# A change to a kernel

A Trainium2 kernel in Tile. Each change is traced through the code before it is run; then its result is given, and at the end why.

## The reference

~~~python
import jax, jax.numpy as jnp
from jax import lax
import numpy as np
D_MODEL = 1024
BATCH = 1
SEQ = 1024
DEPTH = 2
N_MIXERS = 2
N_A_LAYERS = (DEPTH + 1) // 2
N_B_LAYERS = DEPTH // 2
HGRN_EXPAND = 128
HGRN_HEADS = D_MODEL // HGRN_EXPAND
HGRN_HEAD_K = HGRN_EXPAND
HGRN_HEAD_V = D_MODEL // HGRN_HEADS
HGRN_CHUNK = 32
CONV_WIDTH = 31
D_FF = 4 * D_MODEL
DEEPNORM_ALPHA = (2.0 * DEPTH) ** 0.25
DEEPNORM_BETA = (8.0 * DEPTH) ** -0.25
LN_EPS = 1e-5
RMS_EPS = 1e-6
GATE_EPS = 1e-6
kernel_name = "hgrn2_conformer_interleaved_deepnorm"
def layer_norm(x, g, b):
    x32 = x.astype(jnp.float32)
    mu = jnp.mean(x32, axis=-1, keepdims=True)
    var = jnp.mean(jnp.square(x32 - mu), axis=-1, keepdims=True)
    y = (x32 - mu) * lax.rsqrt(var + LN_EPS) * g.astype(jnp.float32) + b.astype(jnp.float32)
    return y.astype(x.dtype)
def chunkwise_gated_recurrence(q, k, v, b):
    C = q.shape[-2]
    causal = jnp.tril(jnp.ones((C, C), dtype=bool))[:, :, None]
    def step(S, inp):
        qc, kc, vc, bc = inp
        diff = bc[..., :, None, :] - bc[..., None, :, :]
        decay = jnp.where(causal, jnp.exp(jnp.where(causal, diff, 0.0)), 0.0)
        scores = jnp.einsum('bhtd,bhsd,bhtsd->bhts', qc, kc, decay)
        o = (jnp.einsum('bhts,bhsv->bhtv', scores, vc)
             + jnp.einsum('bhtd,bhdv->bhtv', qc * jnp.exp(bc), S))
        b_last = bc[..., -1:, :]
        S = (jnp.exp(b_last)[..., 0, :, None] * S
             + jnp.einsum('bhsd,bhsv->bhdv', kc * jnp.exp(b_last - bc), vc))
        return S, o
    S0 = jnp.zeros(q.shape[1:3] + (q.shape[-1], v.shape[-1]), jnp.float32)
    _, o = lax.scan(step, S0, (q, k, v, b))
    return o
def hgrn2_mixer(h, w_in, lb, norm_g, w_out):
    B_, S_, D = h.shape
    H, dk, dv, C = HGRN_HEADS, HGRN_HEAD_K, HGRN_HEAD_V, HGRN_CHUNK
    nC = S_ // C
    proj = h @ w_in
    q, fz, v, g = jnp.split(proj, 4, axis=-1)
    q = jax.nn.silu(q.astype(jnp.float32))
    lb32 = lb.astype(jnp.float32)
    f = lb32 + (1.0 - lb32) * jax.nn.sigmoid(fz.astype(jnp.float32))
    log_f = jnp.log(jnp.maximum(f, GATE_EPS))
    k = 1.0 - f
    def to_chunks(t, d):
        return t.astype(jnp.float32).reshape(B_, nC, C, H, d).transpose(1, 0, 3, 2, 4)
    qc, kc, vc = to_chunks(q, dk), to_chunks(k, dk), to_chunks(v, dv)
    bc = jnp.cumsum(to_chunks(log_f, dk), axis=-2)
    o = chunkwise_gated_recurrence(qc, kc, vc, bc)
    o = o.transpose(1, 0, 3, 2, 4).reshape(B_, S_, H, dv)
    o = o * lax.rsqrt(jnp.mean(jnp.square(o), axis=-1, keepdims=True) + RMS_EPS)
    o = o * norm_g.astype(jnp.float32).reshape(H, dv)
    o = o.reshape(B_, S_, D) * jax.nn.silu(g.astype(jnp.float32))
    return o.astype(h.dtype) @ w_out
def conformer_conv_mixer(h, w_pw1, b_pw1, w_dw, b_dw, ln_g, ln_b, w_pw2, b_pw2):
    u = h @ w_pw1 + b_pw1
    a, gate = jnp.split(u, 2, axis=-1)
    u = a * jax.nn.sigmoid(gate)
    u = lax.conv_general_dilated(
        u, w_dw[:, None, :].astype(u.dtype), window_strides=(1,), padding=[(CONV_WIDTH - 1, 0)],
        dimension_numbers=('NWC', 'WIO', 'NWC'), feature_group_count=D_MODEL) + b_dw
    u = jax.nn.silu(layer_norm(u, ln_g, ln_b))
    return u @ w_pw2 + b_pw2
def setup_inputs(seed: int = 0) -> dict:
    key = jax.random.key(seed)
    ks = jax.random.split(key, 20)
    D, F, K = D_MODEL, D_FF, CONV_WIDTH
    beta = DEEPNORM_BETA
    def nrm(k, shape, scale):
        return jax.random.normal(k, shape, jnp.float32) * scale
    x = nrm(ks[0], (BATCH, SEQ, D), 1.0)
    ln_mix_g = 1.0 + nrm(ks[1], (DEPTH, D), 0.02)
    ln_mix_b = nrm(ks[2], (DEPTH, D), 0.02)
    ln_ffn_g = 1.0 + nrm(ks[3], (DEPTH, D), 0.02)
    ln_ffn_b = nrm(ks[4], (DEPTH, D), 0.02)
    ffn_w1 = nrm(ks[5], (DEPTH, D, F), D ** -0.5 * beta)
    ffn_w2 = nrm(ks[6], (DEPTH, F, D), F ** -0.5 * beta)
    col_scale = jnp.concatenate([jnp.ones((2 * D,), jnp.float32), jnp.full((D,), beta, jnp.float32),
                                 jnp.ones((D,), jnp.float32)])
    a_w_in = nrm(ks[7], (N_A_LAYERS, D, 4 * D), D ** -0.5) * col_scale
    a_lb_logits = nrm(ks[8], (N_A_LAYERS, D), 0.5)
    a_norm_g = 1.0 + nrm(ks[9], (N_A_LAYERS, D), 0.02)
    a_w_out = nrm(ks[10], (N_A_LAYERS, D, D), D ** -0.5 * beta)
    b_w_pw1 = nrm(ks[11], (N_B_LAYERS, D, 2 * D), D ** -0.5)
    b_b_pw1 = nrm(ks[12], (N_B_LAYERS, 2 * D), 0.02)
    b_w_dw = nrm(ks[13], (N_B_LAYERS, K, D), K ** -0.5)
    b_b_dw = nrm(ks[14], (N_B_LAYERS, D), 0.02)
    b_ln_g = 1.0 + nrm(ks[15], (N_B_LAYERS, D), 0.02)
    b_ln_b = nrm(ks[16], (N_B_LAYERS, D), 0.02)
    b_w_pw2 = nrm(ks[17], (N_B_LAYERS, D, D), D ** -0.5 * beta)
    b_b_pw2 = nrm(ks[18], (N_B_LAYERS, D), 0.02)
    return {"x": x, "ln_mix_g": ln_mix_g, "ln_mix_b": ln_mix_b, "ln_ffn_g": ln_ffn_g, "ln_ffn_b": ln_ffn_b,
            "ffn_w1": ffn_w1, "ffn_w2": ffn_w2,
            "a_w_in": a_w_in, "a_lb_logits": a_lb_logits, "a_norm_g": a_norm_g, "a_w_out": a_w_out,
            "b_w_pw1": b_w_pw1, "b_b_pw1": b_b_pw1, "b_w_dw": b_w_dw, "b_b_dw": b_b_dw,
            "b_ln_g": b_ln_g, "b_ln_b": b_ln_b, "b_w_pw2": b_w_pw2, "b_b_pw2": b_b_pw2}
def reference(x, ln_mix_g, ln_mix_b, ln_ffn_g, ln_ffn_b, ffn_w1, ffn_w2,
              a_w_in, a_lb_logits, a_norm_g, a_w_out,
              b_w_pw1, b_b_pw1, b_w_dw, b_b_dw, b_ln_g, b_ln_b, b_w_pw2, b_b_pw2):
    lb_soft = jax.nn.softmax(a_lb_logits.astype(jnp.float32), axis=0)
    lb_all = jnp.cumsum(lb_soft, axis=0) - lb_soft[0]
    for i in range(DEPTH):
        j = i // N_MIXERS
        if i % N_MIXERS == 0:
            mix = hgrn2_mixer(x, a_w_in[j], lb_all[j], a_norm_g[j], a_w_out[j])
        else:
            mix = conformer_conv_mixer(x, b_w_pw1[j], b_b_pw1[j], b_w_dw[j], b_b_dw[j],
                                       b_ln_g[j], b_ln_b[j], b_w_pw2[j], b_b_pw2[j])
        x = layer_norm(DEEPNORM_ALPHA * x + mix, ln_mix_g[i], ln_mix_b[i])
        ff = jnp.square(jax.nn.relu(x @ ffn_w1[i])) @ ffn_w2[i]
        x = layer_norm(DEEPNORM_ALPHA * x + ff, ln_ffn_g[i], ln_ffn_b[i])
    return x
_drawn_inputs = setup_inputs
def setup_inputs(seed=0):
    import zlib
    import numpy as np
    out = dict(_drawn_inputs(seed))
    spreads = {}
    factors = {'a_norm_g': 8.0,
     'b_b_pw1': 8.0,
     'b_b_dw': 7.133,
     'b_ln_g': 8.0,
     'b_ln_b': 8.0,
     'b_b_pw2': 4.16}
    for name, (base, spread) in spreads.items():
        noise = np.random.default_rng([zlib.crc32(name.encode()), seed]).standard_normal(out[name].shape)
        drawn = base * np.exp(spread * noise) if base else spread * noise
        out[name] = __import__('jax').numpy.asarray(drawn.astype(out[name].dtype))
    for name, factor in factors.items():
        out[name] = (out[name] * factor).astype(out[name].dtype)
    return out
~~~

## The kernel

This version passes the check below. Parts that the changes do not touch are left out, as marked.

~~~python
from contextlib import ExitStack
from math import prod
import concourse.bass as bass
import concourse.tile as tile
from concourse import mybir
from concourse.masks import make_identity
F32 = mybir.dt.float32
F32R = mybir.dt.float32r
I32 = mybir.dt.int32
AF = mybir.ActivationFunctionType
ALU = mybir.AluOpType
PSUM = bass.MemoryType.PSUM
P = 128
D = 1024
S = 1024
KB = D // P
H = 8
HT = 512
NTB = HT // P
TAPS = 31
PAD = TAPS - 1
NFC = 8
ALPHA = 4.0 ** 0.25
LN_EPS = 1e-5
RMS_EPS = 1e-6
GATE_EPS = 1e-6
QSCALE = 2.0**-30
NRM, LB, BPW1, BDW, CLG, CLB, TAP = 0, 8, 16, 32, 40, 48, 56
NPAR = TAP + KB * TAPS
KBYTES = 220
PAIRS = [("q", 0), ("q", 1), ("q", 2), ("q", 3), ("g", 0), ("q", 4), ("q", 5), ("g", 1), ("q", 6), ("q", 7), ("g", 2), ("g", 3)]
NPOOL = 12
SEQ = "P00 P01 P02 P03 P04 P05 P06 P07 P10 P11 P12 P13 N0 P14 F0 P15 S0 P16 P17 UA0 UA1 UA2 UA3 UA4 N1 UA5 F1 UA6 S1 UA7 UB0 UB1 UB2 UB3 UB4 UB5 UB6 UB7"
ORDER = (1, 2, 6, 5, 7, 3, 4)
class Ring:
    def __init__(self, views):
        self.views, self.at = list(views), 0
    def __call__(self):
        self.at += 1
        return self.views[(self.at - 1) % len(self.views)]
class Slots:
    def __init__(self, nc, vector, slots, raws=None, spare=None, rate=0, when=()):
        self.nc, self.vector, self.slots, self.raws = nc, vector, slots, raws
        self.queue, self.todo, self.behind = [], [], []
        self.spare, self.rate, self.when, self.made = spare, rate, when, 0
    def plan(self, aps):
        self.todo.extend(aps)
    def split(self, slot, raw, c=slice(None)):
        self.nc.scalar.copy(out=slot[:, 0, c], in_=raw[:, c])
        self.vector.tensor_tensor(out=slot[:, 1, c], in0=raw[:, c], in1=slot[:, 0, c].bitcast(F32), op=ALU.subtract)
    def load(self, pieces=1):
        src, slot = self.todo.pop(0), self.slots()
        self.queue.append(slot)
        if isinstance(src, tuple):
            for i in range(2):
                self.nc.sync.dma_start(out=slot[:, i].bitcast(F32), in_=src[i])
            yield
            return
        raw = self.raws() if self.raws else slot[:, 1].bitcast(F32)
        if self.behind:
            self.nc.gpsimd.tensor_copy(out=raw[:, :1], in_=self.behind.pop())
        step = 1024 // pieces
        for i in range(pieces):
            c = slice(i * step, (i + 1) * step)
            self.nc.sync.dma_start(out=raw[:, c], in_=src[:, c])
            self.split(slot, raw, c)
            yield
        self.count(slot)
    def count(self, slot):
        if self.spare:
            self.made += 1
            if self.made in self.when and self.made * self.rate // 8 > (self.made - 1) * self.rate // 8:
                self.spare(slot[:, 1, :1].bitcast(F32))
    def ahead(self, n):
        while self.todo and len(self.queue) < n:
            for _ in self.load():
                pass
    def take(self, n=1):
        self.ahead(n)
        got, self.queue = self.queue[:n], self.queue[n:]
        return got
class Forms(Slots):
# ... lines 83 to 85 left out
    def form(self, raw):
        slot = self.slots()
        self.split(slot, raw)
        self.queue.append(slot)
        self.count(slot)
    def add(self, x, y, out=None):
        out = self.sums() if out is None else out
        self.vector.tensor_tensor(out=out, in0=x, in1=y, op=ALU.add)
        return out
    def unit(self, aps, skip=0):
        a = []
        for ap in aps:
            a.append(self.raws())
            self.nc.sync.dma_start(out=a[-1], in_=ap)
        for x in a[skip:2]:
            self.form(x)
            yield
        s1 = self.add(a[2], a[3])
        s2 = self.add(s1, a[0])
        self.form(s2)
        yield
        self.form(s1)
        yield
        s2 = self.add(s2, a[1], s2)
        self.form(self.add(a[0], a[2], a[2]))
        yield
        self.form(s2)
        yield
        self.form(a[3])
        yield
    def ahead(self, n):
        while self.todo and len(self.queue) < n:
            units = self.todo[0]
            if isinstance(units[0], tuple):
                units = self.todo[0] = [self.unit(*u) for u in units]
            if all([next(u, units) is None for u in units]):
                continue
            self.todo.pop(0)
# ... lines 124 to 133 left out
class Background:
# ... lines 135 to 149 left out
    def step(jobs):
        at = next(jobs[0], jobs)
        if at is jobs:
            jobs.pop(0)
        return at is not WAIT
# ... lines 155 to 161 left out
    def done(self):
# ... lines 163 to 172 left out
def body(ctx, tc, d, out):
    nc = tc.nc
    cst = ctx.enter_context(tc.tile_pool(name="cst", bufs=1))
    stat = ctx.enter_context(tc.tile_pool(name="stat", bufs=4))
    dram = ctx.enter_context(tc.tile_pool(name="dram", bufs=1, space=bass.MemoryType.DRAM))
    space = ctx.enter_context(tc.tile_pool(name="space", bufs=1)).ring(KBYTES * 1024)
    banks = ctx.enter_context(tc.tile_pool(name="ps", bufs=1, space=PSUM)).tile([P, 8, HT], F32, name="ps")
    edge = [0]
    def view(kb, shape, dt=F32, name="t"):
        at, top = int(kb * 1024), KBYTES * 1024
        if at < edge[0]:
            if edge[0] < top:
                space.tile([P, (top - edge[0]) // 4], F32, name="gap")
            edge[0] = 0
        if at > edge[0]:
            space.tile([P, (at - edge[0]) // 4], F32, name="gap")
        edge[0] = at + (prod(shape) + 7) // 8 * 32
        return space.tile([P, *shape], dt, name=name)
# ... lines 191 to 200 left out
    class Room:
        def __init__(self, parts, want):
            self.rings = {}
            parts = [list(p) for p in parts]
            for name, (shape, n, *dt) in sorted(want.items(), key=lambda w: -prod(w[1][0])):
                kb, at = (prod(shape) + 7) // 8 / 32, []
                for _ in range(n):
                    part = next(p for p in parts if p[1] - p[0] >= kb)
                    at.append(part[0])
                    part[0] += kb
                self.rings[name] = ring(at, shape, name, *dt)
        def __call__(self, name):
            return self.rings[name]()
# ... lines 214 to 217 left out
    rings = {"mm": bank((0, 1, 2)), "aux": bank((3, 4))}
# ... lines 219 to 222 left out
    def product(ps, parts, start=True):
        n = len(parts)
        for i, ((lh, ll), (rh, rl)) in enumerate(parts):
# ... lines 226 to 242 left out
    def wide(xt, t, ws):
        return [(two(xt, k, slice(t * P, (t + 1) * P)), two(ws[k // 2], slice((k % 2) * HT, (k % 2 + 1) * HT))) for k in range(KB)]
# ... lines 245 to 249 left out
    ident = cst.tile([P, P], F32, name="ident")
    wide_t, rows = (HT,), (NTB, P)
    XF, VS, VO = {}, {}, {}
    x00, x10, x01, x11, t6 = [view(kb, (4, HT), F32, "xr") for kb in run(112, 5, 8)]
    a0, a1, a2, a3, s7 = [view(kb, (2, 1024), F32, "vr") for kb in run(152, 5, 8)]
    vd = [[dram.tile([P, NTB, HT], F32, name=f"vd{m}{n}") for n in range(2)] for m in range(2)]
    ticks, waiting = [0], []
    def later(n, job):
        if n:
            waiting.append((ticks[0] + n, job))
        else:
            job()
    def tick(n=1):
        for _ in range(n):
            ticks[0] += 1
            for at, job in [w for w in waiting if w[0] <= ticks[0]]:
                waiting.remove((at, job))
                job()
# ... lines 268 to 274 left out
    def block_sums(name, layer, c, after=None, gap=0):
# ... lines 276 to 284 left out
        for i, part in enumerate(parts):
# ... lines 286 to 291 left out
        nc.scalar.copy(out=hi, in_=raw)
# ... lines 293 to 295 left out
    def form_v(i):
        at = {1: (80, 88), 2: (96, 104), 5: (192, 200), 6: (208, 80), 7: (192, 200), 3: (208, 184), 4: (192, 200)}[i]
        VS[i] = [view(kb, (2, 1024), F32R, "vw") for kb in at]
    def outs_v(i):
        VO[i] = [view({1: 64, 6: 144, 5: 112, 4: 136}[i] + 2 * t, wide_t, F32, "vo") for t in range(NTB)]
    def cut_x(i, raw, ks=range(4)):
        if i not in XF:
            form_x(i)
        for k in ks:
            cut(XF[i][:, 0, k], XF[i][:, 1, k], raw[:, k])
    def cut_v(i, raw):
        form_v(i)
        for j in range(2):
            cut(VS[i][j][:, 0], VS[i][j][:, 1], raw[:, j])
# ... lines 310 to 315 left out
    def v_form(i):
        return [[(two(XF[i], k, slice(t * P, (t + 1) * P)), two(VS[i][k // 2], slice((k % 2) * HT, (k % 2 + 1) * HT))) for k in range(4)] for t in range(NTB)]
    def v_out(i, t):
        ps = banks[:, 4 + t] if i in (2, 5, 3) else banks[:, t]
        o = VO[{1: 1, 2: 1, 6: 6, 3: 6, 5: 5, 7: 5, 4: 4}[i]][t]
        if i in (1, 6, 5):
            nc.scalar.copy(out=o, in_=ps)
            return
        if i == 4:
            nc.scalar.activation(o, ps, AF.Copy, scale=-1.0)
        elif i == 7:
            vector.scalar_tensor_tensor(out=o, in0=o, scalar=-1.0, in1=ps, op0=ALU.mult, op1=ALU.subtract)
        else:
            vector.tensor_tensor(out=o, in0=o, in1=ps, op=ALU.add)
        m, n = {2: (0, 0), 3: (0, 1), 7: (1, 1), 4: (1, 0)}[i]
        nc.sync.dma_start(out=vd[m][n][:, t, :], in_=o)
    def v_products(i, jobs=()):
        for t, parts in enumerate(v_form(i)):
            product(banks[:, 4 + t] if i in (2, 5, 3) else banks[:, t], parts, i in (1, 2, 5))
            v_out(i, t)
            if t < len(jobs):
                jobs[t]()
            tick(4)
    early_order = ExitStack()
    early_order.enter_context(tc.manual_schedule(engines={mybir.EngineType.DVE, mybir.EngineType.Activation}))
    for k in range(4):
        nc.sync.dma_start(out=x00[:, k], in_=d["xT"][0, :, k, :])
        nc.sync.dma_start(out=a0[:, k // 2, (k % 2) * HT : (k % 2 + 1) * HT], in_=d["wv"][0, k // 2, :, (k % 2) * HT : (k % 2 + 1) * HT])
    load_x(x10, 0, 4)
# ... lines 345 to 348 left out
    for k in range(4):
        c = slice((k % 2) * HT, (k % 2 + 1) * HT)
        cut(XF[1][:, 0, k], XF[1][:, 1, k], x00[:, k])
        cut(VS[1][k // 2][:, 0, c], VS[1][k // 2][:, 1, c], a0[:, k // 2, c])
    products([banks[:, t] for t in range(NTB)], v_form(1))
    load_x(x01, 1, 0)
    load_v(a2, 1, 0)
    load_v(a3, 1, 2)
    load_x(x11, 1, 4)
# ... lines 358 to 361 left out
    make_identity(nc, ident)
# ... lines 363 to 365 left out
    nc.gpsimd.memset(qs, QSCALE)
    def power_m_half(dst, src, n):
        nc.gpsimd.tensor_tensor(out=dst, in0=src, in1=nhalf[:, :n], op=ALU.pow)
    def add_v(out, x, y):
        for j in range(2):
            vector.tensor_tensor(out=out[:, j], in0=x[:, j], in1=y[:, j], op=ALU.add)
    def sum_v(out, i):
        for j in range(2):
            nc.sync.dma_start(out=out[:, j], in_=vsum[i, j])
    def diff(out, x, y, ks):
        for k in ks:
            vector.tensor_tensor(out=out[:, k], in0=x[:, k], in1=y[:, k], op=ALU.subtract)
    def minus(out, x, y, ks):
        for k in ks:
# ... lines 380 to 404 stand in the diff
    sum_v(s7, 0)
    sum_v(a1, 1)
    lg = par[:, LB : LB + H]
    sm = cst.tile([P, 4, H], F32, name="sm")
    lb, oml, nrm = cst.tile([P, H], F32, name="lb"), cst.tile([P, H], F32, name="oml"), cst.tile([P, H], F32, name="nrm")
    def bounds():
        vector.tensor_tensor(out=sm[:, 0], in0=lg, in1=lg, op=ALU.subtract)
        nc.scalar.activation(sm[:, 1], sm[:, 0], AF.Exp)
        vector.reciprocal(sm[:, 2], sm[:, 1])
        vector.tensor_tensor(out=sm[:, 3], in0=sm[:, 1], in1=sm[:, 2], op=ALU.mult)
# ... lines 415 to 423 stand in the diff
    zd = [dram.tile([P, H, HT], F32, name=f"zd{n}") for n in range(2)]
    fs = ring((152, 156, 128, 132), (2, HT), "fs", F32R)
    free = [view(kb, wide_t, F32, "pr") for kb in run(112, 5, 2)]
    total = view(122, wide_t, F32, "total")
    made, blocks_of, at_block, at_form = [], {}, [0], [0]
    def load_block():
        p, b = divmod(at_block[0], 4)
        if p < len(PAIRS) and free:
            at_block[0] += 1
            raw = blocks_of[p, b] = free.pop(0)
            nc.sync.dma_start(out=raw, in_=d["wp"][p, b])
    def make_form():
        p, i = divmod(at_form[0], 7)
        if p == len(PAIRS):
            return
        at_form[0] += 1
        i, b, s = ORDER[i], [blocks_of.get((p, k)) for k in range(4)], fs()
        hi, lo = s[:, 0], s[:, 1]
        def plus(out, x, y):
            vector.tensor_tensor(out=out, in0=x, in1=y, op=ALU.add)
        if i == 6:
            plus(total, b[0], b[3])
            plus(b[1], b[1], total)
        elif i == 5:
            plus(b[2], b[2], b[3])
        cut(hi, lo, total if i == 6 else b[{1: 0, 2: 1, 5: 2, 7: 0, 3: 1, 4: 3}[i]])
        if i == 2:
            plus(b[0], b[0], b[2])
        made.append(s)
# ... lines 453 to 477 stand in the diff
        mul(Q, Q, F)
        T = p1("T")
# ... lines 480 to 582 stand in the diff
            nc.scalar.activation(sg, t, AF.Sigmoid)
            vector.tensor_tensor(out=out, in0=t, in1=sg, op=ALU.mult)
        else:
            nc.scalar.activation(sg, ps, AF.Sigmoid, scale=-1.0)
            vector.scalar_tensor_tensor(out=out, in0=ps, scalar=-1.0, in1=sg, op0=ALU.mult, op1=ALU.mult)
    def settled(kind, j, m, n, t, ps=None):
        if kind == "g":
            if t is None:
                t = p1("t")
# ... lines 592 to 603 stand in the diff
                nc.scalar.activation(K, ps, AF.Sigmoid, scale=-1.0)
            nc.scalar.activation(K, K, AF.Identity, bias=lb[:, j : j + 1], scale=oml[:, j : j + 1])
    turn_of = {"z": 0, "a": 1, "b": 2}
    def pair_product(p, i, f, st):
        kind, j = PAIRS[p]
        ps = banks[:, st["banks"]["a" if i == 2 else "b" if i in (5, 3) else "z"]]
        for k in range(4):
            (lh, ll), (rh, rl) = two(f, slice(k * P, (k + 1) * P)), two(XF[i], k)
            group = {"skip_group_check": i not in (1, 2, 5)}
            tensor.matmul(ps, lh, rh, start=i in (1, 2, 5) and k == 0, stop=False, **group)
            tensor.matmul(ps, lh, rl, start=False, stop=False, **group)
            tensor.matmul(ps, ll, rh, start=False, stop=k == 3, **group)
            if k < 3:
                slot()
        if i in (1, 6, 5):
            if i == 5:
                gate_some(True)
            st[i] = p1("t")
            nc.scalar.copy(out=st[i], in_=ps)
        elif i == 2:
            vector.tensor_tensor(out=st[1], in0=st[1], in1=ps, op=ALU.add)
            settled(kind, j, 0, 0, st[1])
        elif i == 7:
            vector.scalar_tensor_tensor(out=st[5], in0=st[5], scalar=-1.0, in1=ps, op0=ALU.mult, op1=ALU.subtract)
            settled(kind, j, 1, 1, st[5])
        elif i == 3:
            vector.tensor_tensor(out=st[6], in0=st[6], in1=ps, op=ALU.add)
            settled(kind, j, 0, 1, st[6])
        else:
# ... lines 633 to 654 stand in the diff
        tick()
        pace[0] += pace[1]
        while pace[0] >= 1:
            pace[0] = pace[0] - 1 if step() else 0.0
    def gate_out(h, half):
        u, g = p1("u"), gates.pop((h, half))
        nc.sync.dma_start(out=u, in_=od[h][half])
        def rest():
            mul(u, u, g)
            nc.sync.dma_start(out=zd[half][:, h, :], in_=u)
            stored.add((h, half))
        pending.append(rest)
        later(6, lambda: pending and pending[0] is rest and pending.pop(0)())
    pending, stored = [], set()
    def gate_some(force=False):
        for h, half in sorted(gates):
            if h < H - 2:
                while force and (h, half) not in done:
                    step()
                if (h, half) in done and (force or not pending):
                    while pending:
                        pending.pop(0)()
                    gate_out(h, half)
# ... lines 678 to 684 stand in the diff
    wa.plan([d["wout"][1, i] for i in range(4)])
    def into(half, h, u):
        cut(oT[half][:, 0, h, :], oT[half][:, 1, h, :], u)
    def gated(half, hs):
        for h in hs:
            u = back[0]()
            nc.sync.dma_start(out=u, in_=zd[half][:, h, :])
            into(half, h, u)
    def tail(i):
        if i == 6:
# ... lines 695 to 704 stand in the diff
            gated(0, range(H - 2))
        elif i == 3:
            for half in range(2):
                u, g = back[0](), gates.pop((H - 2, half))
                nc.sync.dma_start(out=u, in_=od[H - 2][half])
                mul(u, u, g)
# ... lines 711 to 717 stand in the diff
        assert (H - 1, half) in done
        u, g = lastly[half], gates.pop((H - 1, half))
        mul(u, u, g)
        into(half, H - 1, u)
    for _ in range(5):
        load_block()
# ... lines 724 to 754 stand in the diff
            if (7 * p + ORDER.index(i)) % 8 == 1 and p < len(PAIRS) - 1:
                block_sums(*to_sum.pop(0), gap=12)
            gate_some()
# ... lines 758 to 774 stand in the diff
    last_head(1)
    tick(100)
    assert not waiting and not pending
    order.close()
    def split(hi, lo, ps, scale=None):
        if scale is None:
            nc.scalar.copy(out=hi, in_=ps)
            vector.tensor_tensor(out=lo, in0=ps, in1=hi.bitcast(F32), op=ALU.subtract)
        else:
            nc.scalar.activation(hi, ps, AF.Copy, scale=scale)
            vector.scalar_tensor_tensor(out=lo, in0=ps, scalar=scale, in1=hi.bitcast(F32), op0=ALU.mult, op1=ALU.subtract)
    def vec(kb, name, layer):
        t = view(kb, (D,), F32, name)
        nc.sync.dma_start(out=t, in_=d[name][layer].partition_broadcast(P))
        return t
    def gain(kb, name, layer):
        return vec(kb, f"{name}_g", layer), vec(kb + 4, f"{name}_b", layer)
    def half_stats(bs, yt, j):
        vector.bn_stats(bs[:, j], yt[:, j * HT : (j + 1) * HT])
    def rstd_of(bs):
        mv = stat.tile([P, 5], F32, tag="mv", name="mv")
        vector.bn_aggr(mv[:, 0:2], bs)
        vector.tensor_scalar(out=mv[:, 2:3], in0=mv[:, 1:2], scalar1=LN_EPS, scalar2=None, op0=ALU.add)
        power_m_half(mv[:, 3:4], mv[:, 2:3], 1)
        return mv
    def moments(yt):
        bs = stat.tile([P, 2, 6], F32, tag="bs", name="bs")
# ... lines 802 to 805 left out
    def act_norm(yt, g, b, junk, behind=None):
        if behind is not None:
            nc.gpsimd.tensor_copy(out=junk[:, :1], in_=behind)
        m = stat.tile([P, 5], F32, tag="mv", name="mv")
        nc.scalar.activation(junk, yt, AF.Copy, accum_out=m[:, 0:1])
        vector.tensor_scalar(out=m[:, 1:2], in0=m[:, 0:1], scalar1=-1.0 / D, scalar2=None, op0=ALU.mult)
        nc.scalar.activation(junk, yt, AF.Square, bias=m[:, 1:2], accum_out=m[:, 2:3])
        vector.tensor_scalar(out=m[:, 3:4], in0=m[:, 2:3], scalar1=1.0 / D, scalar2=LN_EPS, op0=ALU.mult, op1=ALU.add)
        power_m_half(m[:, 4:5], m[:, 3:4], 1)
        vector.scalar_tensor_tensor(out=yt, in0=yt, scalar=m[:, 1:2], in1=g, op0=ALU.add, op1=ALU.mult)
        vector.scalar_tensor_tensor(out=yt, in0=yt, scalar=m[:, 4:5], in1=b, op0=ALU.mult, op1=ALU.add)
    def norm(yt, g, b):
        mu, rs = moments(yt)
        vector.scalar_tensor_tensor(out=yt, in0=yt, scalar=mu, in1=g, op0=ALU.subtract, op1=ALU.mult)
        vector.scalar_tensor_tensor(out=yt, in0=yt, scalar=rs, in1=b, op0=ALU.mult, op1=ALU.add)
    def turn(yt, xt, t, k0, nk):
        for k in range(0, nk, 4):
            pt = aux()
            for j in range(4):
                tensor.transpose(pt[:, j, :], yt[:, (k0 + k + j) * P : (k0 + k + j + 1) * P], ident)
            split(xt[:, 0, k : k + 4, t * P : (t + 1) * P], xt[:, 1, k : k + 4, t * P : (t + 1) * P], pt)
# ... lines 827 to 832 left out
    ahead = [("wpw1", (j, i)) for j in range(KB) for i in (1, 0)] + [("wpw2", (n, k)) for n in range(2) for k in range(4)] + [("w1", (i,)) for i in range(13)]
    def blocks(name, layer, c):
        return [d[name][layer, c, q] for q in range(4)]
    def forms_of(x, out, only=(5, 6, 7, 4)):
        t = {i: out(i) for i in only}
        if 5 in only:
            vector.tensor_tensor(out=t[5], in0=x[0][0], in1=x[0][1], op=ALU.subtract)
            vector.scalar_tensor_tensor(out=t[6], in0=t[5], scalar=-1.0, in1=x[1][1], op0=ALU.mult, op1=ALU.subtract)
        if 7 in only:
            vector.tensor_tensor(out=t[7], in0=x[1][1], in1=x[0][1], op=ALU.subtract)
        if 4 in only:
            vector.scalar_tensor_tensor(out=t[4], in0=t[6], scalar=-1.0, in1=x[1][0], op0=ALU.mult, op1=ALU.subtract)
        return t
    rings["mm"] = bank((0, 1, 2, 5, 6, 7))
    g, b = gain(192, "ln_mix", 0)
    y = [view(160 + 16 * h, (NTB, D), F32, "y") for h in range(2)]
    for half in range(2):
        for t in range(NTB):
            nc.sync.dma_start(out=y[half][:, t], in_=d["x"][half * HT + t * P : half * HT + (t + 1) * P])
    ts, t4s = ring(run(200, 2, 2), wide_t, "t"), ring(run(212, 4, 2), wide_t, "t4")
    early = [Slots(nc, vector, slots((204,), "fw"), raws((0,))), Slots(nc, vector, slots((112, 120), "fw"), raws((96, 100)))]
    early.append(Slots(nc, vector, slots((144,), "fw"), raws((152,))))
    xf = {i: view(kb, (2, 4, HT), F32R, f"x1f{i}") for i, kb in ((6, 0), (5, 16), (3, 32), (1, 64), (2, 80), (7, 96), (4, 128))}
# ... lines 856 to 871 left out
    for half in range(2):
# ... lines 873 to 889 left out
    class Up:
# ... lines 891 to 896 left out
        def put(self, hr, m, n, t, src, scale):
            nc.scalar.activation(t, src, AF.Relu, scale=scale)
            nc.scalar.activation(hr[:, m, n], t, AF.Square)
        def settle(self, c):
            for q in range(2):
                self.first(self.of[c], q)
# ... lines 903 to 905 left out
        def form(self, c, i, f, copies=None, late=False):
            u = self.of.setdefault(c, {})
            for q in range(2):
# ... lines 909 to 920 left out
                else:
# ... lines 922 to 927 left out
                    m, n, scale = {7: (1, 1, -1.0), 3: (0, 1, 1.0)}[i]
# ... lines 929 to 937 left out
    def up_half(layer, c, half, w, st, xt):
        hr = st["hr"]()
        mine = hr if half == 0 else hr[:, :, 1]
        if half == 1:
            nc.sync.dma_start(out=hr[:, :, 0], in_=ha[c].rearrange("p (a n) -> p a n", n=256))
        for j in range(4):
# ... lines 944 to 949 left out
            at = slice(j % 2 * 4 + j // 2, j % 2 * 4 + j // 2 + 3, 2)
# ... lines 951 to 962 left out
    def down_all(y, fw, fh, after, then=None, first=None):
# ... lines 964 to 966 left out
        def one(gi, i, f, h, start=False):
# ... lines 968 to 980 left out
        for i in ORDER:
# ... lines 982 to 991 left out
            if i == 3:
                rings["aux"] = bank((4, 5))
                rows = [lambda gi=gi: after(gi // 2, 2 + gi % 2) for gi in range(4)]
# ... lines 995 to 1012 left out
    def spare(after):
        if not hold:
            return
        slot, raw = hold
        now = stat.tile([P, 2, 4], F32, tag="ss", name="ss")[:, 0, :1]
# ... lines 1018 to 1025 left out
        if ahead:
            name, at = ahead.pop(0)
# ... lines 1028 to 1049 left out
    up.ws = bank((6, 7, 3, 4))
# ... lines 1051 to 1067 left out
        for half in range(2):
# ... lines 1069 to 1147 left out
    def convolve(half, j, u, sums, other):
# ... lines 1149 to 1164 left out
        def back():
            pt = aux()
# ... lines 1167 to 1199 left out
    def finish(half):
        st = sT[half]
        def one(j):
            pt = rings["aux"]()
# ... lines 1204 to 1272 left out
        if (half, t) not in ((1, 0), (1, 1)):
# ... lines 1274 to 1285 left out
def _layout(inputs):
# ... lines 1287 to 1294 left out
    def wide(m):
        return m.reshape(4, 2, P, 2, HT).transpose(3, 0, 2, 1, 4)
# ... lines 1297 to 1340 left out
~~~

## The check

Each version is built for the chip and then run in the instruction-level simulator with its race detector on. The run must end, and the outputs must be finite and agree with the reference within bounds. A version can fail by a data race, a semaphore race, a deadlock, NaN or inf, wrong values, a read of memory that it has not written, or a refusal by the build. The simulator fills memory that was never written with NaN and refuses most reads of bytes that still belong to an earlier tile. Tile gives a tile its slot at its first write; tiles of one tag take their slots in the order in which the code first writes them, while other ready work may be reordered; a deadlock over slots is found when the kernel is built.

## Change 1, to the kernel above

~~~diff
--- before.py
+++ after.py
@@ -380,25 +380,24 @@
             vector.scalar_tensor_tensor(out=out[:, k], in0=x[:, k], scalar=-1.0, in1=y[:, k], op0=ALU.mult, op1=ALU.subtract)
     cut_x(2, x10)
     cut_v(2, a1)
+    diff(x00, x00, x01, (0,))
     for k in range(4):
-        diff(x00, x00, x01, (k,))
+        if k < 3:
+            diff(x00, x00, x01, (k + 1,))
         cut_x(5, x00, (k,))
     add_v(a2, a2, a3)
     for t in range(NTB):
         v_out(1, t)
     cut_v(5, a2)
     def x6(*ks):
-        for k in ks:
-            minus(t6, x00, x11, (k,))
-            cut_x(6, t6, (k,))
+        minus(t6, x00, x11, ks)
+        cut_x(6, t6, ks)
     def x7(*ks):
-        for k in ks:
-            diff(x01, x11, x01, (k,))
-            cut_x(7, x01, (k,))
+        diff(x01, x11, x01, ks)
+        cut_x(7, x01, ks)
     def x4(*ks):
-        for k in ks:
-            minus(x10, t6, x10, (k,))
-            cut_x(4, x10, (k,))
+        minus(x10, t6, x10, ks)
+        cut_x(4, x10, ks)
     v_products(2, [lambda: x6(0, 1), lambda: x6(2, 3), lambda: add_v(a0, a2, a0), lambda: cut_v(6, a0)])
     outs_v(5)
     assert not waiting
@@ -415,9 +414,11 @@
         vector.tensor_tensor(out=lb, in0=sm[:, 3], in1=sm[:, 3], op=ALU.subtract)
         vector.tensor_scalar(out=oml, in0=lb, scalar1=-1.0, scalar2=1.0, op0=ALU.mult, op1=ALU.add)
         vector.tensor_scalar(out=nrm, in0=par[:, NRM : NRM + H], scalar1=1.0 / QSCALE, scalar2=None, op0=ALU.mult)
-    v_products(5, [lambda: x4(0, 1), lambda: x4(2, 3), bounds])
+    v_products(5, [lambda: x7(0, 1), lambda: x7(2, 3)])
+    cut_v(7, s7)
+    x4(0, 1, 2, 3)
     outs_v(6)
-    v_products(6, [lambda: x7(0, 1), lambda: x7(2, 3), lambda: cut_v(7, s7)])
+    v_products(6, [bounds])
     v_products(7, [lambda: cut_x(3, x11, (0, 1)), lambda: cut_x(3, x11, (2, 3)), lambda: cut_v(3, a1)])
     outs_v(4)
     od = [[dram.tile([P, HT], F32, name=f"od{h}{n}") for n in range(2)] for h in range(H)]
@@ -453,25 +454,22 @@
         if i in (5, 7, 3, 4):
             free.append(b[{5: 2, 7: 0, 3: 1, 4: 3}[i]])
             load_block()
-    rps = {"pd": 3, "pe": 4, "pc": 5, "po": 6}
-    def ps1(name):
-        return banks[:, 7, :P] if name == "pst" else banks[:, rps[name]].rearrange("p (a b) -> p a b", a=NTB)
+    level_ps, out_ps = (banks[:, k : k + 2].rearrange("p k (a b) -> p (k a) b", b=P) for k in (3, 5))
+    state_ps = banks[:, 7, :P]
     count = {"at": 0}
     qk, gates, vts = {}, {}, {}
     def mul(o, a, b):
         vector.tensor_tensor(out=o, in0=a, in1=b, op=ALU.mult)
     def cutout(t, at, dims):
         return bass.AP(tensor=t.tensor, offset=t.offset + at, ap=[t.ap[0], *dims])
-    def load_values(i):
-        if i < 2 * H:
-            h, half = divmod(i, 2)
-            vts[i] = view(176, rows, F32, "v") if i == 2 * H - 1 else vs()
-            nc.sync.dma_start(out=vts[i], in_=vd[h // 4][half][:, :, h % 4 * P : (h % 4 + 1) * P])
-    def recurrence(h, half):
-        B = qk[h, half]
+    def load_values(i, at=None):
+        h, half = divmod(i, 2)
+        vts[i] = vs() if at is None else at
+        nc.sync.dma_start(out=vts[i], in_=vd[h // 4][half][:, :, h % 4 * P : (h % 4 + 1) * P])
+    def recurrence(h):
+        B = qk[h]
         Q, K = B[:, 0], B[:, 1]
-        vt = vts.pop(2 * h + half)
-        load_values(2 * h + half + 1)
+        n2 = 2 * HT
         F = p1("f")
         vector.tensor_scalar(out=F, in0=K, scalar1=GATE_EPS, scalar2=None, op0=ALU.max)
         nc.scalar.activation(K, K, AF.Identity, bias=qs, scale=-QSCALE)
@@ -480,103 +478,120 @@
         totals = {1: F}
         at = 0
         for n in (2, 4, 8, 16, 32, 64, 128):
-            totals[n] = T[:, at : at + HT // n]
-            at += HT // n
-        def grow(n):
+            totals[n] = T[:, at : at + n2 // n]
+            at += n2 // n
+        def total(n):
             t = totals[n].rearrange("p (b s) -> p s b", s=2)
             mul(totals[2 * n], t[:, 0], t[:, 1])
-            nb = HT // (2 * n)
-            o = cutout(Q, n, [[HT - n, 2], [2 * n, nb], [1, n]])
+        def scale(n):
+            nb = n2 // (2 * n)
+            o = cutout(Q, n, [[n2 - n, 2], [2 * n, nb], [1, n]])
             mul(o, o, cutout(totals[n], 0, [[1, 2], [2, nb], [0, n]]))
-        def levels(ps, a, b, n=P):
-            for s in range(0, HT, n):
-                tensor.matmul(ps[:, s // P, :], a[:, s : s + n], b[:, s : s + n], start=True, stop=True)
-        def put(i, ps):
-            vector.copy_predicated(A, mask[:, i : i + 1, :].to_broadcast([P, NTB, P]).bitcast(I32), ps)
-        grow(1)
+        def grow(n):
+            total(n)
+            scale(n)
+        def levels(a, b, n=P):
+            for s in range(0, n2, n):
+                tensor.matmul(level_ps[:, s // P, :], a[:, s : s + n], b[:, s : s + n], start=True, stop=True)
+        def put(i):
+            vector.copy_predicated(A, mask[:, i : i + 1, :].to_broadcast([P, 2 * NTB, P]).bitcast(I32), level_ps)
+        total(1)
+        yield
+        scale(1)
         grow(2)
         yield
+        if h == H - 1:
+            for half in range(2):
+                load_values(2 * h + half, F[:, half * HT : (half + 1) * HT].rearrange("p (a b) -> p a b", a=NTB))
         rt, kd = p1("rt"), p1("kd")
+        total(4)
         vector.reciprocal(rt, totals[4])
-        other, mine = [[HT - 4, 2], [8, P // 2], [1, 4]], [[HT + 4, 2], [8, P // 2], [1, 4]]
+        yield
+        other, mine = [[n2 - 4, 2], [8, P], [1, 4]], [[n2 + 4, 2], [8, P], [1, 4]]
         nc.scalar.copy(out=cutout(kd, 4, other), in_=cutout(B, 4, other))
-        mul(cutout(kd, 0, mine), cutout(B, 0, mine), cutout(rt, 0, [[1, 2], [2, P // 2], [0, 4]]))
-        yield
-        grow(4)
+        mul(cutout(kd, 0, mine), cutout(B, 0, mine), cutout(rt, 0, [[1, 2], [2, P], [0, 4]]))
+        yield
+        scale(4)
         yield
         A = at_[count["at"] % 2]
         count["at"] += 1
-        pe, pd = ps1("pe"), ps1("pd")
-        levels(pe, K, Q)
+        levels(K, Q)
         grow(8)
-        levels(pd, kd[:, 1], kd[:, 0])
-        put(1, pe)
-        put(0, pd)
-        yield
-        pc = ps1("pc")
-        levels(pc, K, Q)
-        grow(16)
+        put(1)
+        yield
+        levels(kd[:, 1], kd[:, 0])
+        put(0)
+        total(16)
+        yield
+        levels(K, Q)
+        scale(16)
+        total(32)
         yield
         for n in (32, 64):
-            for s in range(0, HT, 2 * n):
+            for s in range(0, n2, 2 * n):
                 c, r = divmod(s, P)
-                tensor.matmul(pc[r : r + n, c, r + n : r + 2 * n], K[:, s : s + n], Q[:, s + n : s + 2 * n], start=True, stop=True)
-            grow(n)
-            yield
-        put(2, pc)
-        nk = NTB - half
-        dec = totals[P]
-        pk = ps1("pd")
+                tensor.matmul(level_ps[r : r + n, c, r + n : r + 2 * n], K[:, s : s + n], Q[:, s + n : s + 2 * n], start=True, stop=True)
+            scale(n)
+            if n == 32:
+                total(64)
+                yield
+        put(2)
+        dec = p1("dec")
+        vector.tensor_copy(out=dec, in_=totals[P])
+        yield
+        nk = 2 * NTB - 1
         for c in range(nk):
-            tensor.transpose(pk[:, c, :], K[:, c * P : (c + 1) * P], ident)
+            tensor.transpose(level_ps[:, c, :], K[:, c * P : (c + 1) * P], ident)
         kt = p1("kt")
-        nc.scalar.copy(out=kt[:, :nk], in_=pk[:, :nk])
-        yield
-        po = ps1("po")
-        state = carry.pop(h) if half else None
-        for c in range(NTB):
-            vc = vt[:, c]
+        nc.scalar.copy(out=kt[:, :nk], in_=level_ps[:, :nk])
+        yield
+        state = None
+        o, on = kd[:, 0].rearrange("p (a b) -> p a b", b=P), kd[:, 1]
+        def settle(half):
+            ss = stat.tile([P, 2, 4], F32, tag="ss", name="ss")
+            sq = p1("sq")
+            for c in range(NTB):
+                nc.scalar.activation(sq[:, c * P : (c + 1) * P], out_ps[:, half * NTB + c, :], AF.Square, scale=1.0 / QSCALE, accum_out=ss[:, 0, c : c + 1])
+            vector.tensor_scalar(out=ss[:, 1], in0=ss[:, 0], scalar1=1.0 / P, scalar2=RMS_EPS, op0=ALU.mult, op1=ALU.add)
+            power_m_half(ss[:, 0], ss[:, 1], 4)
+            for c in range(NTB):
+                nc.scalar.activation(o[:, half * NTB + c], out_ps[:, half * NTB + c, :], AF.Copy, scale=ss[:, 0, c : c + 1])
+        def give(half):
+            part = slice(half * HT, (half + 1) * HT)
+            for c in range(half * NTB, half * NTB + NTB):
+                tensor.transpose(out_ps[:, c, :], o[:, c], ident)
+            nc.scalar.activation(on[:, part], out_ps[:, half * NTB : half * NTB + NTB].rearrange("p a b -> p (a b)"), AF.Copy, scale=nrm[:, h : h + 1])
+            if h == H - 1:
+                lastly[half] = on[:, part]
+            else:
+                nc.sync.dma_start(out=od[h][half], in_=on[:, part])
+            done.add((h, half))
+        for c in range(2 * NTB):
+            vc = vts[2 * h + c // NTB][:, c % NTB]
             if state is None:
-                tensor.matmul(po[:, c, :], A[:, c, :], vc, start=True, stop=True)
+                tensor.matmul(out_ps[:, c, :], A[:, c, :], vc, start=True, stop=True)
             else:
-                tensor.matmul(po[:, c, :], A[:, c, :], vc, start=True, stop=False)
-                tensor.matmul(po[:, c, :], Q[:, c * P : (c + 1) * P], state, start=False, stop=True)
-            if half == 0 or c < NTB - 1:
-                pst = ps1("pst")
-                tensor.matmul(pst, kt[:, c, :], vc, start=True, stop=True)
+                tensor.matmul(out_ps[:, c, :], A[:, c, :], vc, start=True, stop=False)
+                tensor.matmul(out_ps[:, c, :], Q[:, c * P : (c + 1) * P], state, start=False, stop=True)
+            if c < nk:
+                tensor.matmul(state_ps, kt[:, c, :], vc, start=True, stop=True)
                 new = p1("state")
                 if state is None:
-                    vector.tensor_copy(out=new, in_=pst)
+                    vector.tensor_copy(out=new, in_=state_ps)
                 else:
-                    vector.scalar_tensor_tensor(out=new, in0=state, scalar=dec[:, c : c + 1], in1=pst, op0=ALU.mult, op1=ALU.add)
+                    vector.scalar_tensor_tensor(out=new, in0=state, scalar=dec[:, c : c + 1], in1=state_ps, op0=ALU.mult, op1=ALU.add)
                 state = new
-            if c < NTB - 1:
-                yield
-        if half == 0:
-            carry[h] = state
-        yield
-        ss = stat.tile([P, 2, 4], F32, tag="ss", name="ss")
-        sq = p1("sq")
-        for c in range(NTB):
-            nc.scalar.activation(sq[:, c * P : (c + 1) * P], po[:, c, :], AF.Square, scale=1.0 / QSCALE, accum_out=ss[:, 0, c : c + 1])
-        vector.tensor_scalar(out=ss[:, 1], in0=ss[:, 0], scalar1=1.0 / P, scalar2=RMS_EPS, op0=ALU.mult, op1=ALU.add)
-        power_m_half(ss[:, 0], ss[:, 1], 4)
-        o = p1("o")
-        for c in range(NTB):
-            nc.scalar.activation(o[:, c], po[:, c, :], AF.Copy, scale=ss[:, 0, c : c + 1])
-        yield
-        yield
-        pt = ps1("pe")
-        for c in range(NTB):
-            tensor.transpose(pt[:, c, :], o[:, c], ident)
-        on = p1("u" if h == H - 1 else "on")
-        nc.scalar.activation(on, pt.rearrange("p a b -> p (a b)"), AF.Copy, scale=nrm[:, h : h + 1])
-        if h == H - 1:
-            lastly[half] = on
-        else:
-            nc.sync.dma_start(out=od[h][half], in_=on)
+            if c % NTB == NTB - 1:
+                settle(c // NTB)
+                if h < H - 2:
+                    load_values(2 * h + 2 + c // NTB)
+            if c == 6:
+                give(0)
+            yield
+        yield
+        yield
+        give(1)
     lastly = {}
-    carry = {}
     def swish(out, t, ps=None):
         sg = p1("sq")
         if ps is None:
@@ -592,12 +607,13 @@
             swish(t, t, ps)
             gates[2 * j + m, n] = t
             return
-        if (j, n) not in qk:
-            qk[j, n] = p1("qk")
+        if j not in qk:
+            qk[j] = p1("qk")
+        part = slice(n * HT, (n + 1) * HT)
         if m == 0:
-            swish(qk[j, n][:, 0], t)
+            swish(qk[j][:, 0, part], t)
         else:
-            K = qk[j, n][:, 1]
+            K = qk[j][:, 1, part]
             if ps is None:
                 nc.scalar.activation(K, t, AF.Sigmoid)
             else:
@@ -633,22 +649,21 @@
             settled(kind, j, 1, 0, None, ps)
         slot()
     recs, active, done, pace, alone = [], [], set(), [0.0, 0.0], [False]
+    LAG = 12
     def step():
-        if recs and (not active or len(active) == 1 and active[0][2] >= 7):
-            at = recs.pop(0)
-            active.append([at, recurrence(*at), 0])
+        if recs and (not active or len(active) == 1 and active[0][2] >= LAG):
+            active.append([recs[0], recurrence(recs.pop(0)), 0])
         if not active:
             return False
-        if len(active) == 1 and (recs or active[0][0] == (0, 0)):
+        if len(active) == 1 and (recs or active[0][0] == 0):
             alone[0] = not alone[0]
             if alone[0]:
                 return True
         one = active[0]
-        if len(active) == 2 and active[0][2] - active[1][2] > 7:
+        if len(active) == 2 and active[0][2] - active[1][2] > LAG:
             one = active[1]
         one[2] += 1
         if next(one[1], one) is one:
-            done.add(one[0])
             active.remove(one)
         return True
     def slot():
@@ -678,7 +693,7 @@
         while force and pending:
             pending.pop(0)()
     oT, back = [], []
-    wb_at, wa_at, wb_raw, wa_raw = iter((152, 144, 128, 136)), iter((112, 120, 96, 104)), [], []
+    wb_at, wa_at, wb_raw, wa_raw = iter((136, 144, 152, 128)), iter((112, 120, 96, 104)), [], []
     wb = Slots(nc, vector, lambda: view(next(wb_at), (2, 1024), F32R, "wb"), lambda: wb_raw[0]())
     wa = Slots(nc, vector, lambda: view(next(wa_at), (2, 1024), F32R, "wa"), lambda: wa_raw[0]())
     wb.plan([d["wout"][0, i] for i in range(4)])
@@ -695,10 +710,9 @@
             wb_raw.append(raws((112, 116)))
             wb.ahead(1)
         elif i == 5:
-            assert (H - 2, 1) in done
-            wb.ahead(2)
             oT.extend([half_x(0, "oT"), half_x(32, "oT")])
         elif i == 7:
+            assert not any(a[0] == H - 2 and a[2] < 21 for a in active)
             wb.ahead(3)
             back.append(ring(run(64, 8, 2), wide_t, "back"))
             assert len(stored) == 2 * H - 4
@@ -711,7 +725,6 @@
                 into(half, H - 2, u)
         elif i == 4:
             wb.ahead(4)
-            last_head(0)
             wa_raw.append(raws((80, 84)))
             wa.ahead(4)
     def last_head(half):
@@ -724,31 +737,30 @@
     v_products(3, [lambda: cut_v(4, a3), make_form, make_form])
     v_products(4, [make_form])
     early_order.close()
-    fs.views += [view(kb, (2, HT), F32R, "fs") for kb in (160, 164)]
-    make_form()
+    fs.views.append(view(160, (2, HT), F32R, "fs"))
+    two_t, chunks = (2 * HT,), (2 * NTB, P)
     p1 = Room(
-        ((144, 152), (168, KBYTES)),
+        ((144, 152), (164, 172), (136, 144), (172, KBYTES)),
         {
-            "qk": ((2, HT), 6), "t": (wide_t, 4), "sq": (wide_t, 2), "at": (rows, 2), "T": (wide_t, 2),
-            "kt": (rows, 1), "o": (rows, 1), "v": (rows, 1), "on": (wide_t, 1), "u": (wide_t, 2), "mask": ((3, P), 1), "rt": ((P,), 1), "state": ((P,), 2),
+            "qk": ((2, 2 * HT), 3), "kd": ((2, 2 * HT), 1), "at": (chunks, 2), "f": (two_t, 1), "T": (two_t, 1), "kt": (chunks, 1), "t": (wide_t, 4),
+            "sq": (wide_t, 2), "u": (wide_t, 2), "mask": ((3, P), 1), "rt": ((2 * P,), 1), "state": ((P,), 2), "dec": ((2 * NTB,), 2),
         },
     )
     vs = ring((124, 126), rows, "v")
-    vs.views += p1.rings["v"].views
-    p1.rings.update(Room(((136, 144),), {"kd": ((2, HT), 1), "f": (wide_t, 2)}).rings)
     mask = p1("mask")
     at_ = [p1("at") for _ in range(2)]
     nc.sync.dma_start(out=mask, in_=d["mask"])
     for t in at_:
         nc.gpsimd.memset(t, 0.0)
-    load_values(0)
+    for i in range(2):
+        load_values(i)
     for p, (kind, j) in enumerate(PAIRS):
         st = {"banks": dict(turn_of)}
         turn_of = {"z": turn_of["a"], "a": turn_of["b"], "b": turn_of["z"]}
-        pace[1] = 240 / 308 if p else 0.0
+        pace[1] = 212 / 308 if p else 0.0
         for i in ORDER:
             if kind == "q" and i == 2:
-                while any(a[0][0] <= j - 3 for a in active) or recs and recs[0][0] <= j - 3:
+                while any(a[0] <= j - 3 for a in active) or recs and recs[0] <= j - 3:
                     step()
             pair_product(p, i, made.pop(0), st)
             make_form()
@@ -758,17 +770,24 @@
             if p == len(PAIRS) - 1:
                 tail(i)
         if kind == "q":
-            recs += [(j, 0), (j, 1)]
+            recs.append(j)
     ws = [wb.take(4), wa.take(4)]
     early_out = ((0, 0), (1, 0), (2, 0))
-    for (t, n), ps in zip(early_out, (banks[:, i] for i in range(3))):
-        for k, ((lh, ll), (rh, rl)) in enumerate(wide(oT[0], t, ws[n])):
-            tensor.matmul(ps, lh, rh, start=k == 0, stop=False)
-            tensor.matmul(ps, lh, rl, start=False, stop=False)
-            tensor.matmul(ps, ll, rh, start=False, stop=k == KB - 1)
-            tick()
-            if k % 2:
-                step()
+    def one_block(t, n, ps, k):
+        (lh, ll), (rh, rl) = wide(oT[0], t, ws[n])[k]
+        tensor.matmul(ps, lh, rh, start=k == 0, stop=False)
+        tensor.matmul(ps, lh, rl, start=False, stop=False)
+        tensor.matmul(ps, ll, rh, start=False, stop=k == KB - 1)
+    starts = list(zip(early_out, (banks[:, i] for i in range(3))))
+    for (t, n), ps in starts:
+        for k in range(KB - 1):
+            one_block(t, n, ps, k)
+            slot()
+    while (H - 1, 0) not in done:
+        step()
+    last_head(0)
+    for (t, n), ps in starts:
+        one_block(t, n, ps, KB - 1)
     while step():
         pass
     gated(1, range(H - 2))
~~~

### Trace

1. Hunks in order.
 - Early x forms: `diff`, `x6`, `x7` and `x4` take several `k` per call group. Buffers x00, x01, x10, t6.
 - `v_products(5)` now runs `x7`, then `cut_v(7, s7)` and `x4`. `bounds` moves to `v_products(6)`.
 - `recurrence`: one generator per head over 1024 columns. PSUM: banks 3-4 `level_ps`, 5-6 `out_ps`, 7 `state_ps`. Tags kd, f, T, kt, at, rt and dec change size; `o` and `on` live in kd.
 - `settled`: `qk[j]` with column halves.
 - `step`: `LAG = 12`, integer heads.
 - `wb_at` becomes (136, 144, 152, 128). `wb.ahead(2)` leaves tail 5, and `last_head(0)` leaves tail 4.
 - `fs.views` gains one view (160) instead of two. One `make_form()` call goes. `Room` gets new parts and sizes. Pace is 212/308.
 - End: the last k of the three early output groups comes after `last_head(0)`.

2. Early reorder. Does `x7` destroy something `x4` needs? `x7` overwrites x01 with x11 - x01; `x4` reads t6 and x10 only. t6 was written by `x6` in `v_products(2)`. x01's other reader, `diff(x00, x00, x01, ...)`, came before. `cut_v(7, s7)` takes 192 and 200, which are also VS[5]'s places, and it now stands after `v_products(5)`, VS[5]'s last use. `form_x` is left out, so the XF places cannot be checked fully. `VO[1]` at 64..72 is last used in `v_products(2)`. Nothing fails here on the printed lines.

3. `bounds` writes lb, oml and nrm in `v_products(6)`. The first readers are `settled` and `give`, both later. Closed.

4. Room sum, first fit by size, in KiB. qk at 8 each takes 144, 164, 136; kd 172-180; at 180 and 184; f 188; T 192; kt 196; t 200-208; sq 208-212; u 212-216; mask 216-217.5; rt 217.5-218.5; state to 219.5; two dec of 32 bytes end at 219.5625, below 220. T needs 512+256+...+8 = 1016 columns of 1024. It fits, and fs at 160-164 touches no room part.

5. PSUM. Product banks are 0, 1, 2; head work uses 3 to 7. A matmul of the head work writes at most 128 columns, inside one bank. `level_ps` spans two banks for a VectorE read, and `state_ps` is one block. The level groups are each start=True, stop=True. In `out_ps`, chunk c has a start=True and then an accumulating matmul directly behind it, with no other start in that bank between. `give(0)` at c == 6 transposes into chunks 0-3 (bank 5) while chunks 4-7 are in bank 6. That matches the Trainium skill's PSUM page, where a `first_mm` clears only its own bank. Closed.

6. State and values. `kt` holds nk = 7 chunks, and state updates run for c < 7. Two `state` slots alternate, each new one reading the previous. For head 7, `load_values` into halves of F comes after `scale(1)`, the last reader of `totals[1]`. `dec` copies 8 totals. Closed.

7. Yields of one head: 12 before the chunk loop, 8 in it, 2 after. With 22 yields, `a[2] < 21` false means the chunk loop is past, so Q and K of head 6 are finished with at tail 7. Slots: heads 0..7 take 144, 164, 136, 144, 164, 136, 144, 164. So 136 belongs last to head 5 and 144 to head 6. The first wb at 136 needs head 5 finished; the second at 144 comes at tail 7. The q wait at head 7 only forces heads up to 4. Whether pace finishes head 5 by tail 6: four slots per product, 212/308 per slot, about 19 steps per pair, and PAIRS leaves two g pairs at the end. Probably yes.

8. fs ring. How many forms stand ahead? `v_products(3, [..., make_form, make_form])` gives 2 and `v_products(4, [make_form])` gives 1. The removed call made it 4; now it is 3. The ring has 5 views, and one form is used while 3 wait, so no form is overwritten early. Form n sits at n % 5: forms 80 and 81 at 152 and 156, forms 82 and 83 at 128 and 132. wb's third slot (152) comes at tail 7, after product 81; the fourth (128) at tail 4, after product 83. Closed for fs.

9. The raw blocks: does anything else rest on forms being four ahead? Tail 6 runs
 `wb_raw.append(raws((112, 116)))` and `wb.ahead(1)`,
 which lay raw views over `free = [view(kb, ...) for kb in run(112, 5, 2)]`, the places 112, 114, 116, 118, 120. If DVE and ACT keep code order, the forms reading what the first raw view covers must be traced by then. There are 12 * 7 = 84 forms. Tail 6 of pair 11 comes after 77 + 3 = 80 products, each followed by `make_form()`. Before the change: 4 + 80 = 84, all made. After it: 3 + 80 = 83. Form 83 (pair 11, index 6, i = 4) is still to come, at the `make_form()` after product i = 5. It does `cut(hi, lo, b[3])`.

10. Where is block (11, 3)? Frees go b2, b0, b1, b3, each followed at once by `load_block`. With views 0..4: pair 0 = (0,1,2,3), pair 1 = (4,2,0,1), pair 2 = (3,0,4,2), pair 3 = (1,4,3,0), pair 4 = (2,3,1,4), pair 5 = (0,1,2,3). The period is 5, so pair 11 = pair 1 and its b3 is view 1, at 114-116. The first raw view is 1024 floats at 112-116 (it is written over `c` up to 1024). They overlap.

11. Consequence. The DMA in `wb.load` into raw 112 is the first write of a tile over block (11, 3), so it waits for that tile's release. The release depends on every accessor, including the later cut. `wb.load` then runs `split`: `nc.scalar.copy` and a DVE subtract that need the DMA. The cut of form 83 stands behind them in code order. The closing `order.close()` suggests DVE and ACT are kept in code order here as in `early_order`; the opening line is left out. With that order ACT waits on the DMA, the DMA on the release, and the release on an ACT copy behind it: a cycle. If the order were free, the cut might be hoisted.

12. Remaining places. wb slot 136 and `last_head(0)` at the end: `while (H - 1, 0) not in done: step()` precedes it, and `give` fills `lastly` before it adds to done. The last k = 7 block reads oT's head 7 after `into`. Closed.

13. Weighing. The certain finding is the missing fourth form: block (11, 3) at 114 is read after the raw view at 112 has taken its bytes in code order. It does not depend on pacing. The likeliest form is a slot deadlock found at build; a refused read of another tile's bytes ranks second.

Verdict before the run: it deadlocks (chance of passing: 8 in 100).

### Result

The version produced NaN or inf.

~~~text
NonfiniteError: dt.float32@ps_70_set+2560:[[4096, 128], [1, 128]]_acted has 13815 nonfinite elements, 84.320068359375%
~~~

## Trying a fix

Offset 2560 is 5 * 512 in `ps`: chunk 0 of `out_ps`. The suffix `_acted` points to an activation on it, likely the `Square` in `settle(0)`, 13815 of 16384 values overflowing. The changed line placing `o, on` in `kd` sets it off: `kd` has one place, yet two heads overlap. With `LAG = 12`, the old head's step 15 writes `o`; the new head's step 4 refills `kd`; old step 18, `give(0)`, transposes that and writes `on`, scaled by `nrm` (about 2**30), over `kd[:, 1]`; new step 7 reads it as keys. `Square` scales by 2**30 again, passing fp32's range. A repair needs storage free from step 15 until 22. The Room is full; `kt` qualifies: its chunks die in order, and the next head writes it only at step 11.

~~~diff
--- before.py
+++ after.py
@@ -547,5 +547,5 @@
         yield
         state = None
-        o, on = kd[:, 0].rearrange("p (a b) -> p a b", b=P), kd[:, 1]
+        o, on = kt, kt.rearrange("p a b -> p (a b)")
         def settle(half):
             ss = stat.tile([P, 2, 4], F32, tag="ss", name="ss")
~~~

Each half of `o` covers `kt` chunks whose state products are traced, and chunk 7 was unused. `on` replaces `o` after its transposes. The following head stands at step 9 at most when the old one reaches 22, so its `kt` copy at 11 comes later. No byte is added and no step moves, so the asserts see the same pace. The build's success speaks against the predicted deadlock; a later fault hidden by the overflow is the main risk. Chance of passing: 79 in 100.

The patched version passed the check.

The pass confirms that taking `o` and `on` out of `kd` is enough; the patched version was not run on a chip. It cures the fault: the two heads no longer meet in `kd`, at the price that `kt` stays held until the stores of `on`, or `last_head(1)` for head 7, have read it. The fix text puts `nrm` at about 2**30; the reference scales `a_norm_g` by 8, so if `NRM` holds it, as its use suggests (`_layout` is left out), `nrm` is nearer 2**33, which only hastens the overflow. One guard is looser than before the change: the assert at tail 7 accepts head 6 at count 21, one call before `give(1)`, while tail 3 reads `od[H - 2]` with no printed check on `done` and relies on the steps taken in between; the run showed no fault there.

## Why change 1 failed

A `Ring` hands out the same views in turn, so a tag with one slot gives two live heads the same bytes. Their accesses are then ordered as the code writes them: nothing is refused, but where one head writes before the other's last read the contents are wrong, and a chip would meet them too. Before the change, `p1("o")` and `p1("u" if h == H - 1 else "on")` kept the results out of `kd`.

The trace in hindsight. Step 4 summed the room and step 6 closed the recurrence, yet neither tested `"kd": ((2, 2 * HT), 1)` against the two live heads. Step 1 had noted that `o` and `on` "live in kd"; stepping two generators side by side with `LAG = 12` would have shown the clash.

Step 1 lists `dec` among the tags that change size, but it is a new tag. Step 7 miscounts: 11 yields precede the loop, 21 in all, and the 22nd call runs `give(1)`. A count of 21 still means that the chunk loop is past.

Steps 9 to 11 inferred a deadlock from three forms ahead and the raw view at 112. The build went through, and the patched version passed with those lines unchanged. The index count recounts correctly, but the cycle rested on a left-out line for the engine order; no run isolates why it does not arise. Step 13 called the finding certain and rested its verdict on it, which the runs do not bear out.

To carry over. When a change stores results in a ring view that interleaved generators share, step both generators through the scheduler and compare each one's first write with the other's last read. Where the two uses overlap, such reuse of the same view draws no slot or race complaint, only wrong bytes.
